# A change to a kernel

A Trainium2 kernel in raw Bass. Each change is traced through the code before it is run; then its result is given, and at the end why.

## The inputs

From the reference program:

~~~python
D_MODEL = 1024
BATCH = 1
SEQ = 1024
DEPTH = 1
DEC_BATCH = 8
DEC_SEQ = 16
PAST_LEN = 512
CHUNK = 64
Q_BLOCK = 128
EPS = 1e-6
D_FF = 2816
MLA_HEADS = 8
Q_LORA = 384
KV_LORA = 256
NOPE_DIM = 64
ROPE_DIM = 32
MLA_V_DIM = 64
ROPE_THETA = 10000.0
FOX_HEADS = 8
FOX_HEAD_DIM = 64
FOX_W = FOX_HEADS * FOX_HEAD_DIM
MIX_W = MLA_HEADS * MLA_V_DIM + FOX_W
IN_COLS = Q_LORA + KV_LORA + ROPE_DIM + 3 * FOX_W + FOX_HEADS
kernel_name = "mla_fox_macaron_streaming_step"
_drawn_inputs = setup_inputs
def setup_inputs(seed: int = 0) -> dict:
    key = jax.random.key(seed)
    ks = jax.random.split(key, 32)
    f32 = jnp.float32
    def nrm(k, shape, scale=1.0):
        return jax.random.normal(k, shape, f32) * scale
    def gain(k, n):
        return 1.0 + 0.02 * jax.random.normal(k, (DEPTH, n), f32)
    return {
        "x_prompt": nrm(ks[0], (BATCH, SEQ, D_MODEL)),
        "x_sample": nrm(ks[1], (DEC_BATCH, DEC_SEQ, D_MODEL)),
        "cache_mla_ckv": nrm(ks[2], (DEPTH, DEC_BATCH, PAST_LEN, KV_LORA)),
        "cache_mla_krope": nrm(ks[3], (DEPTH, DEC_BATCH, PAST_LEN, ROPE_DIM)),
        "cache_fox_k": nrm(ks[4], (DEPTH, DEC_BATCH, PAST_LEN, FOX_HEADS, FOX_HEAD_DIM)),
        "cache_fox_v": nrm(ks[5], (DEPTH, DEC_BATCH, PAST_LEN, FOX_HEADS, FOX_HEAD_DIM)),
        "cache_fox_logf": jax.nn.log_sigmoid(3.0 + nrm(ks[6], (DEPTH, DEC_BATCH, PAST_LEN, FOX_HEADS))),
        "g_ffn1_pre": gain(ks[7], D_MODEL),
        "g_ffn1_post": gain(ks[8], D_MODEL),
        "w_ffn1_gu": nrm(ks[9], (DEPTH, D_MODEL, 2 * D_FF), D_MODEL ** -0.5),
        "w_ffn1_down": nrm(ks[10], (DEPTH, D_FF, D_MODEL), D_FF ** -0.5),
        "g_mix_pre": gain(ks[11], D_MODEL),
        "g_mix_post": gain(ks[12], D_MODEL),
        "w_in": nrm(ks[13], (DEPTH, D_MODEL, IN_COLS), D_MODEL ** -0.5),
        "b_forget": 3.0 + 0.1 * nrm(ks[14], (DEPTH, FOX_HEADS)),
        "g_q_latent": gain(ks[15], Q_LORA),
        "w_q_up": nrm(ks[16], (DEPTH, Q_LORA, MLA_HEADS * (NOPE_DIM + ROPE_DIM)), Q_LORA ** -0.5),
        "g_kv_latent": gain(ks[17], KV_LORA),
        "w_kv_up": nrm(ks[18], (DEPTH, KV_LORA, MLA_HEADS * (NOPE_DIM + MLA_V_DIM)), KV_LORA ** -0.5),
        "w_out": nrm(ks[19], (DEPTH, MIX_W, D_MODEL), MIX_W ** -0.5),
        "g_ffn2_pre": gain(ks[20], D_MODEL),
        "g_ffn2_post": gain(ks[21], D_MODEL),
        "w_ffn2_gu": nrm(ks[22], (DEPTH, D_MODEL, 2 * D_FF), D_MODEL ** -0.5),
        "w_ffn2_down": nrm(ks[23], (DEPTH, D_FF, D_MODEL), D_FF ** -0.5),
    }
def setup_inputs(seed=0):
    import zlib
    import numpy as np
    out = dict(_drawn_inputs(seed))
    spreads = {}
    factors = {'g_ffn1_pre': 3.283,
     'g_ffn1_post': 4.945,
     'g_mix_post': 11.92,
     'g_q_latent': 8.0,
     'g_kv_latent': 3.02,
     'g_ffn2_pre': 21.505,
     'g_ffn2_post': 34.792,
     'cache_fox_logf': 4.089}
    for name, (base, spread) in spreads.items():
        noise = np.random.default_rng([zlib.crc32(name.encode()), seed]).standard_normal(out[name].shape)
        drawn = base * np.exp(spread * noise) if base else spread * noise
        out[name] = __import__('jax').numpy.asarray(drawn.astype(out[name].dtype))
    for name, factor in factors.items():
        out[name] = (out[name] * factor).astype(out[name].dtype)
    return out
~~~

## The kernel

This version passes the check below. Parts that the changes do not touch are left out, as marked.

~~~python
import numpy as np
import concourse.bass as bass
from concourse import mybir
from contextlib import ExitStack
F32, F32R, BF16 = mybir.dt.float32, mybir.dt.float32r, mybir.dt.bfloat16
ACT, ALU, AX = mybir.ActivationFunctionType, mybir.AluOpType, mybir.AxisListType
P = 128
D = 1024
KD = D // P
SEQ, DECB, DECT, PAST = 1024, 8, 16, 512
T = SEQ + DECB * DECT
TT = T // P
# ... lines 13 to 17 left out
class Tools:
# ... lines 19 to 22 left out
    def __exit__(self, *e):
        if self.sems and e[0] is None:
# ... lines 25 to 41 left out
def split_product(pe, out, w_hi, w_lo, x_hi, x_lo, first, last):
    pe.matmul(out, w_hi, x_hi, start=first, stop=False)
# ... lines 44 to 59 left out
class Boundary:
    def __init__(self, k, name, acc, acc_ready, ident, post, pre, buffers, flips, turned, groups=(TT,), order=tuple(range(TT)), dve_adds=0):
        self.acc, self.acc_ready, self.ident, self.turned = acc, acc_ready, ident, turned
        self.post, self.pre, self.flips = post, pre, flips
        self.gain, self.resid, self.normed_rows, self.junk = buffers
        self.lag = 2
        self.order = order
        self.at = []
        for g, size in enumerate(groups):
            self.at += [(sum(groups[0:g]), size, j) for j in range(size + (self.lag + 2 if pre else 0))]
        self.steps = len(self.at)
        stats = k.sb(f"{name}_stats", [P, 4, 2, TT])
        self.ssq, self.mean, self.root, self.rstd = [stats[:, n, :, :] for n in range(4)]
        self.gain_in = [k.sem(f"{name}_gain_in{m}") for m in range(2)]
        self.ring = len(self.resid)
        self.resid_in = [k.sem(f"{name}_resid_in{m}") for m in range(self.ring)]
        self.squared, self.mean_ok, self.root_ok, self.rstd_ok, self.normed = [
            [k.sem(f"{name}_{n}_{m}") for m in ("post", "pre")] for n in ("squared", "mean_ok", "root_ok", "rstd_ok", "normed")]
        self.by_dve = dve_adds
        self.summed, self.stored, self.flipped, self.hi_ok, self.lo_ok = [k.sem(f"{name}_{n}") for n in ("summed", "stored", "flipped", "hi_ok", "lo_ok")]
        self.flip_free = self.lo_ok if isinstance(turned, tuple) else self.hi_ok
    def tile(self, s, back):
        base, size, j = self.at[s]
        return base + j - back if 0 <= j - back < size else None
    def row(self, t):
        return self.acc[:, self.order[t], :]
    def stages(self, s):
        return [(m, self.tile(s, back)) for m, back in ((0, 0), (1, self.lag))[0:2 if self.pre is not None else 1] if self.tile(s, back) is not None]
    def load_first(self, sp):
        sp.dma_start(self.gain[0], self.post[0].partition_broadcast(P)).then_inc(self.gain_in[0], 16)
        for t in range(self.ring):
            sp.dma_start(self.resid[t], self.post[2](self.order[t])).then_inc(self.resid_in[t], 16)
        if self.pre is not None:
            sp.dma_start(self.gain[1], self.pre.partition_broadcast(P)).then_inc(self.gain_in[1], 16)
    def load_and_store(self, sp, end=TT, start=0):
        for t in range(start, end):
            sp.wait_ge(self.summed, t + 1)
            sp.dma_start(self.post[3](self.order[t]), self.row(t)).then_inc(self.stored, 16)
            if t + self.ring < TT:
                sp.dma_start(self.resid[t % self.ring], self.post[2](self.order[t + self.ring])).then_inc(self.resid_in[t % self.ring], 16)
        if end == TT:
            sp.wait_ge(self.stored, 16 * TT)
    def act_norm(self, act, s):
        for m, t in self.stages(s):
            if m == 1:
                act.wait_ge(self.summed, t + 1)
                if t >= 2:
                    act.wait_ge(self.flipped, 2 * (t - 2) + 2)
                junk = self.normed_rows[t % 2]
            else:
                self.acc_ready(act, t)
                junk = self.junk
            if t:
                act.wait_ge(self.squared[m], t)
            act.activation(junk, self.row(t), ACT.Square, accum_out=self.ssq[:, m, t:t + 1]).then_inc(self.squared[m], 1)
        for m, t in self.stages(s):
            act.wait_ge(self.mean_ok[m], t + 1)
            act.activation(self.root[:, m, t:t + 1], self.mean[:, m, t:t + 1], ACT.Sqrt).then_inc(self.root_ok[m], 1)
    def act_high(self, act, t):
        for h in range(2):
            act.wait_ge(self.flipped, 2 * t + h + 1)
            if isinstance(self.turned, tuple):
                act.activation(self.turned[0][:, 4 * h:4 * h + 4, self.order[t] * P:self.order[t] * P + P], self.flips(t, h).rearrange("p (k n) -> p k n", k=4), ACT.Copy).then_inc(self.hi_ok, 1)
            else:
                for dst, at, w in self.turned(self.order[t], h):
                    last = act.activation(dst, self.flips(t, h).rearrange("p (k n) -> p k n", k=4)[:, :, at:at + w], ACT.Copy)
                last.then_inc(self.hi_ok, 1)
    def act(self, act, s):
        self.act_norm(act, s)
        if self.pre is not None and self.tile(s, self.lag + 1) is not None:
            self.act_high(act, self.tile(s, self.lag + 1))
    def dve_low(self, dve, t):
        for h in range(2):
            cols = slice(self.order[t] * P, self.order[t] * P + P)
            dve.wait_ge(self.hi_ok, 2 * t + h + 1)
# ... lines 135 to 148 stand in the diff
        for m, t in self.stages(s):
            if t == 0:
                dve.wait_ge(self.gain_in[m], 16)
            if m and t >= 2:
                dve.wait_ge(self.flipped, 2 * (t - 2) + 2)
            dve.wait_ge(self.rstd_ok[m], t + 1)
            dst = self.normed_rows[t % 2] if m else self.row(t)
            dve.scalar_tensor_tensor(dst, self.row(t), self.rstd[:, m, t:t + 1], self.gain[m], ALU.mult, ALU.mult).then_inc(self.normed[m], 1)
        t = self.tile(s, 0)
        if t is not None and t >= TT - self.by_dve:
            self.add(dve, t)
    def add(self, eng, t):
        eng.wait_ge(self.normed[0], t + 1)
        eng.wait_ge(self.resid_in[t % self.ring], 16 * (t // self.ring + 1))
        if t == TT - self.by_dve and t:
            eng.wait_ge(self.summed, t)
        eng.tensor_tensor(self.row(t), self.row(t), self.resid[t % self.ring], ALU.add).then_inc(self.summed, 1)
    def pool(self, pool, t):
        if t < TT - self.by_dve:
            self.add(pool, t)
    def pe(self, pe, t, last_use=lambda t: t - 2):
        pe.wait_ge(self.normed[1], t + 1)
        for h in range(2):
            if last_use(t) >= 0:
                pe.wait_ge(self.flip_free, 2 * last_use(t) + h + 1)
            for c in range(4):
                kk = 4 * h + c
                last = pe.transpose(self.flips(t, h)[:, c * P:c * P + P], self.normed_rows[t % 2][:, kk * P:kk * P + P], self.ident[:, :])
            last.then_inc(self.flipped, 1)
KH = KD // 2
QL, KVL, ROPE, NOPE, VD = 384, 256, 32, 64, 64
H = 8
FW = H * 64
QW = NOPE + ROPE
IN_COLS = QL + KVL + ROPE + 3 * FW + H
FOX_AT = QL + KVL + ROPE
GATE_AT = IN_COLS - H
QC, KC = QL // P, KVL // P
def load_in_group(sp, raw, w_in, columns, loaded):
    src = w_in.rearrange("(k p) n -> p k n", p=P)
    for h in range(2):
        at = 0
        for c0, w in columns:
            sp.dma_start(raw[h][:, :, at:at + w], src[:, h * KH:h * KH + KH, c0:c0 + w]).then_inc(loaded[h], 16)
            at += w
class Latent:
    def __init__(self, nc, base, acc_at, cq, ckv, g_q, g_kv, w_q_up, w_kv_up):
        wide = Region(nc, "latent", base, (3 * QC * H * QW + 2 * KC * D) * 4)
        self.q_hi, self.q_lo = [wide.take(f"q_{n}", [P, QC, H * QW], F32R) for n in ("hi", "lo")]
        self.kv_hi, self.kv_lo = [wide.take(f"kv_{n}", [P, KC, D], F32R) for n in ("hi", "lo")]
        raw_at = wide.at
        q_raw = wide.take("q_raw", [P, QC, H * QW])
        kv_raw = nc.alloc_sbuf_tensor_at("latent_kv_raw", [P, KC, D], F32, offset=raw_at)
        self.weights = [(q_raw[:, :, :], self.q_hi[:, :, :], self.q_lo[:, :, :], w_q_up.rearrange("(k p) n -> p k n", p=P)),
                        (kv_raw[:, :, :], self.kv_hi[:, :, :], self.kv_lo[:, :, :], w_kv_up.rearrange("(k p) n -> p k n", p=P))]
        small = Region(nc, "latent", acc_at + 2 * KH * HALF * 4 + TT * QL * 4, (2 * QL + KVL + 4 * TT * 2) * 4)
        gq_bc, gkv_bc = small.take("gq_bc", [P, QL]), small.take("gkv_bc", [P, KVL])
        self.consts = [(gq_bc[:, :], g_q.partition_broadcast(P)), (gkv_bc[:, :], g_kv.partition_broadcast(P))]
        self.both = [(cq, QL, gq_bc[:, :]), (ckv, KVL, gkv_bc[:, :])]
        stats = small.take("stats", [P, 4, TT, 2])
        self.ssq, self.mean, self.root, self.rstd = [stats[:, n, :, :] for n in range(4)]
        self.junk = small.take("junk", [P, QL])
class InputProjection:
    cols = [[(FOX_AT + n * FW, FW)] for n in range(3)] + [[(0, QL), (GATE_AT, H)], [(QL, KVL + ROPE)]]
    width = [sum(w for _, w in c) for c in cols]
# ... lines 214 to 298 left out
    def tile(self, pe, n, j, w):
        t, opening = self.order[j], isinstance(n, int) and n == 0
        if not opening:
            pe.wait_ge(self.taken, n * TT + (j - self.R + 1))
        elif j >= self.R:
            pe.wait_ge(self.taken, j - self.R + 1)
        for c in range(KD):
            h, kk = divmod(c, KH)
            if j == 0:
                pe.wait_ge(self.lo_ok, n * KD + (c + 1))
            last = split_product(pe, self.prod(j)[:, 0:w], self.xT_hi[:, c, t * P:t * P + P], self.xT_lo[:, c, t * P:t * P + P],
                                 self.hi[h][:, kk, 0:w], self.lo[h][:, kk, 0:w], c == 0, c == KD - 1)
            if j == TT - 1 and c < KD - 1:
                last.then_inc(self.piece_used, 1)
        last.then_inc(self.tile_ok, 1)
# ... lines 314 to 316 left out
NP = 7
P_11, P_66, P_21, P_55, P_43, P_77, P_24 = range(NP)
# ... lines 319 to 336 left out
class Folded:
    def __init__(self, nc, base):
        def part(name, at):
            return nc.alloc_sbuf_tensor_at(f"x_{name}", [P, KH * TH], F32R, offset=base + at)
        self.hi = [part(f"hi{n}", X_HI[n]) for n in range(NP)]
        self.lo = [part(f"lo{n}", X_LO[n]) for n in range(NP)]
        self.raw = [nc.alloc_sbuf_tensor_at(f"x_raw{n}", [P, KH * TH], F32, offset=base + X_LO[n]) for n in range(NP)]
        self.blocks = {(0, 0): self.raw[P_11], (0, 1): self.raw[P_21], (1, 1): self.raw[P_43],
# ... lines 345 to 358 left out
class At:
    def __init__(self, i, n=0):
        self.i, self.n, self.b = i, n, n % 2
        self.first = isinstance(i, int) and 2 * i + n == 0
    def count(self, per, more):
        return self.i * (2 * per) + (self.n * per + more)
    def like(self, per, more):
        return self.i * per + (self.n // 2 * per + more)
    def next(self, by=1):
        return At(self.i, self.n + by)
# ... lines 369 to 373 left out
def feed_forward(nc, tag, ident, acc, acc_at, xT_hi, xT_lo, folded, a_rows, s_rows, t_rows, w_gu, w_down, gu_raw, gu_in, rows_of, entry_pre, exit_post, exit_pre, load_next, follow):
    with Tools(nc, tag) as k:
# ... lines 376 to 381 left out
        for n in range(NP):
# ... lines 383 to 396 left out
        if exit_pre is None:
# ... lines 398 to 400 left out
        made = [k.sem(f"made{n}") for n in range(NP)]
        read = [k.sem(f"read{n}") for n in range(NP)]
# ... lines 403 to 426 left out
        if rows_of:
# ... lines 428 to 437 left out
            entry_gain_in, squared, eps_ok, root_ok, rstd_ok, normed, flipped, turned_ok = [
                k.sem(f"entry_{n}") for n in ("gain_in", "squared", "eps_ok", "root_ok", "rstd_ok", "normed", "flipped", "turned")]
        def place_of(n, c):
            return bank[:, (2 * n + c) % NP, 0:CW[c]]
# ... lines 442 to 449 left out
        if exit_pre is not None:
# ... lines 451 to 458 left out
        tail_steps = range(leave.steps - 5 - (leave.lag + 2 if exit_pre is not None else 0), leave.steps)
        after = follow(k, lambda j: bank[:, (3, 0, 4)[j % 3], :]) if follow is not None else None
        with k.block() as block:
            @block.sync
            def _(sp):
                def gate_up(at):
                    sp.wait_ge(w_lo_ok, at.next(-2).count(NP, NP))
# ... lines 466 to 472 left out
                def pair_weights(i):
                    sp.wait_ge(t_stored, At(i).like(64, 0)) if not isinstance(i, int) or i else None
# ... lines 475 to 483 left out
                def down(n):
                    r, (q, i) = n % RAWS, DOWN_STEP[n]
                    if n < RAWS:
                        sp.wait_ge(made[P_11], 2 * FC)
# ... lines 488 to 498 left out
                    first, second = a_rows[2 * i * P:2 * i * P + P, :], a_rows[2 * i * P + P:2 * i * P + 2 * P, :]
                    if q in (Q_1, Q_2):
                        sp.wait_ge(a_stored[q == Q_2], 32 * (i + 1))
                    main = {Q_1: first[:, 0:HALF], Q_2: second[:, 0:HALF], Q_4: second[:, HALF:SEQ],
                            Q_5: s_rows[0, rows:rows + P, :], Q_6: s_rows[1, rows:rows + P, :], Q_7: s_rows[2, rows:rows + P, :], Q_3: s_rows[3, rows:rows + P, :]}.get(q)
                    if main is not None:
                        sp.dma_start(a_raw[r][:, 0:HALF], main).then_inc(a_in[r], 16)
                    if q in WITH_ROW:
                        sp.dma_start(a_raw[r][:, HALF:HALF + P], (second if q in (Q_2, Q_3) else first)[:, SEQ:T]).then_inc(a_in[r], 16)
# ... lines 508 to 555 left out
                if after is None:
# ... lines 557 to 574 left out
            def _(pool):
                def weight_low(at, n):
                    raw = {P_11: gu_raw[at.b][:, 0:KH, 0:P], P_21: gu_raw[at.b][:, KH:KD, 0:P], P_24: gu_raw[at.b][:, KH:KD, P:2 * P],
                           P_55: sums[0][:, :, :], P_66: sums[1][:, :, :], P_43: sums[2][:, :, :], P_77: gu_raw[at.b][:, 0:KH, P:2 * P]}[n]
                    pool.wait_ge(w_hi_ok, at.count(NP, n + 1))
                    pool.tensor_tensor(w_lo[n][:, :, :], raw, plain(w_hi[n][:, :, :]), ALU.subtract).then_inc(w_lo_ok, 1)
                for n in range(NP):
                    weight_low(At(0), n)
                for n in range(NP):
                    weight_low(At(0, 1), n)
                with pool.Fori(1, FC // 2) as i:
                    for b in range(2):
                        for n in range(NP):
                            weight_low(At(i, b), n)
                for n in range(DOWN_STEPS):
# ... lines 590 to 593 left out
                    if n in NORM_AT and leave.tile(NORM_AT[n], 0) is not None:
# ... lines 595 to 598 left out
            def _(act):
                def weight_high(at, n):
                    raw = {P_11: gu_raw[at.b][:, 0:KH, 0:P], P_21: gu_raw[at.b][:, KH:KD, 0:P], P_24: gu_raw[at.b][:, KH:KD, P:2 * P],
                           P_55: sums[0][:, :, :], P_66: sums[1][:, :, :], P_43: sums[2][:, :, :], P_77: gu_raw[at.b][:, 0:KH, P:2 * P]}[n]
                    if n == P_11:
                        act.wait_ge(gu_in[at.b], at.like(32, 32))
                    if n in (P_55, P_66, P_43, P_77):
                        act.wait_ge(w_sum, at.count(4, {P_55: 1, P_66: 2, P_43: 3, P_77: 4}[n]))
                    if not at.first:
                        act.wait_ge(made[n], at.count(2, 0))
                    act.activation(w_hi[n][:, :, :], raw, ACT.Copy).then_inc(w_hi_ok, 1)
                def keep(at, c):
                    act.wait_ge(made[P_11], at.count(2, c + 1))
                    if not at.first:
                        act.wait_ge(prod_ok, at.count(4, 0))
                    act.activation(gate1[c][:, :], place_of(P_11, c), ACT.Copy).then_inc(read[P_11], 1)
# ... lines 615 to 620 left out
                def tokens_high(c, n):
                    raw = {P_11: folded.block(0, 0, c), P_21: folded.block(0, 1, c), P_43: folded.block(1, 1, c)}.get(n, folded.cols(folded.raw[n], c))
                    if n == P_11 and rows_of:
                        act.wait_ge(turned_ok, (8, 2 * TT)[c])
                    if n in (P_66, P_55, P_77, P_24):
                        act.wait_ge(x_sum, 4 * c + {P_55: 1, P_66: 2, P_24: 4, P_77: 4}[n])
                    act.activation(folded.cols(folded.hi[n], c), raw, ACT.Copy).then_inc(x_hi_ok, 1)
# ... lines 628 to 632 left out
                    if i == 0:
                        act.wait_ge(eps_ok, 1)
                    act.wait_ge(squared, i + 1)
                    act.activation(root[:, i:i + 1], ssq[:, i:i + 1], ACT.Sqrt, bias=eps, scale=1.0 / D).then_inc(root_ok, 1)
                def turned(i):
                    for h in range(2):
                        act.wait_ge(flipped, 2 * i + h + 1)
                        for dst, at, w in folded.pieces(ENTRY_ORDER[i], h):
                            last = act.activation(dst, entry_flip(i, h).rearrange("p (k n) -> p k n", k=KH)[:, :, at:at + w], ACT.Copy)
                        last.then_inc(turned_ok, 1)
                def down_high(n):
                    e, r, (c0, c1) = n % ENTRIES, n % RAWS, columns(n)
                    if n == 0:
                        act.wait_ge(w_lo_ok, NP * FC)
                    if n == 3:
                        for m in (P_21, P_55):
                            act.wait_ge(made[m], 2 * FC)
                    product_free(act, n)
                    act.wait_ge(dn_in[r], 16 * (n // RAWS + 1))
                    act.activation(dn_hi[e][:, :], dn_raw[r][:, :], ACT.Copy).then_inc(dn_hi_ok, 1)
                    act.wait_ge(a_in[r], a_landed(n))
                    act.activation(a_hi[e][:, c0:c1], a_raw[r][:, c0:c1], ACT.Copy).then_inc(a_hi_ok, 1)
                def block_of(at, after):
                    after(0)
                    for c in range(2):
                        keep(at, c)
                    for n in range(1, 4):
                        after(n)
                    for c in range(2):
                        gate_first(at, c)
                    after(4)
                    for c in range(2):
                        gate_second(at, c)
                    for n in range(5, NP):
                        after(n)
                first = At(0)
                if rows_of:
                    for i in range(4):
                        square(i)
                        if i in (1, 2):
                            turned(i - 1)
                    for n in (P_11, P_66, P_21):
                        weight_high(first, n)
                    turned(2)
                    turned(3)
                    square(4)
                    tokens_high(0, P_11)
                    weight_high(first, P_55)
                    square(5)
                    tokens_high(0, P_66)
                    weight_high(first, P_43)
                    turned(4)
                    tokens_high(0, P_21)
                    square(6)
                    weight_high(first, P_77)
                    tokens_high(0, P_55)
                    turned(5)
                    square(7)
                    keep(first, 0)
                    tokens_high(0, P_43)
                    weight_high(first, P_24)
                    turned(6)
                    square(8)
                    tokens_high(0, P_77)
                    turned(7)
# ... lines 698 to 704 stand in the diff
                            keep(first, 0)
                for n in range(NP):
                    tokens_high(1, n)
                gate_first(first, 0)
                gate_second(first, 0)
                keep(first, 1)
                for n in range(4):
                    weight_high(At(0, 1), n)
                gate_first(first, 1)
                weight_high(At(0, 1), 4)
                gate_second(first, 1)
                for n in range(5, NP):
                    weight_high(At(0, 1), n)
                def following(at):
                    return lambda n: weight_high(at.next(), n)
                block_of(At(0, 1), following(At(0, 1)))
                with act.Fori(1, FC // 2 - 1) as i:
                    for b in range(2):
                        block_of(At(i, b), following(At(i, b)))
                block_of(At(0, FC - 2), following(At(0, FC - 2)))
                block_of(At(0, FC - 1), lambda n: down_high(n - 3) if 3 <= n < 6 else None)
                for n in range(3, DOWN_STEPS):
                    down_high(n)
                    if n in NORM_AT:
                        leave.act_norm(act, NORM_AT[n])
                    if n in HIGH_AT:
                        leave.act_high(act, HIGH_AT[n])
                if after is not None:
                    act.wait_ge(leave.stored, 4 * 16)
                    act.wait_ge(leave.normed[1], 4)
                    after.split_high(act, 0)
                for s in tail_steps:
                    leave.act(act, s)
                if after is not None:
                    for n in range(1, after.NG):
                        after.split_high(act, n)
                        if n in (2, 3):
                            after.latent_high(act, n - 2)
                    for j in range(TT):
                        after.square(act, j)
            @block.vector
            def _(dve):
                def weight_sums(at):
                    raw = gu_raw[at.b]
                    gate = [raw[:, 0:KH, 0:P], raw[:, KH:KD, 0:P]]
                    up = [raw[:, 0:KH, P:2 * P], raw[:, KH:KD, P:2 * P]]
                    dve.wait_ge(gu_in[at.b], at.like(32, 32))
                    if not at.first:
                        dve.wait_ge(w_lo_ok, at.count(NP, 0))
                    dve.tensor_tensor(sums[0][:, :, :], up[0], up[1], ALU.add).then_inc(w_sum, 1)
                    dve.wait_ge(w_sum, at.count(4, 1))
                    dve.tensor_tensor(sums[1][:, :, :], sums[0][:, :, :], gate[0], ALU.subtract).then_inc(w_sum, 1)
                    dve.wait_ge(w_sum, at.count(4, 2))
                    dve.tensor_tensor(sums[2][:, :, :], gate[1], sums[1][:, :, :], ALU.subtract).then_inc(w_sum, 1)
                    dve.tensor_tensor(up[0], gate[0], up[0], ALU.subtract).then_inc(w_sum, 1)
                def second(at, c):
                    dve.wait_ge(read[P_11], at.count(2, c + 1))
                    dve.wait_ge(made[P_66], at.count(2, c + 1))
                    dve.tensor_tensor(u2[c][:, :], place_of(P_66, c), gate1[c][:, :], ALU.add).then_inc(read[P_66], 1)
                def gate_first(at, c):
                    dve.wait_ge(made[P_21], at.count(2, c + 1))
                    dve.tensor_tensor(gate1[c][:, :], place_of(P_21, c), gate1[c][:, :], ALU.add).then_inc(read[P_21], 1)
                def fourth(at, c):
                    dve.wait_ge(read[P_66], at.count(2, c + 1))
                    dve.wait_ge(made[P_55], at.count(2, c + 1))
                    dve.tensor_tensor(u4[c][:, :], place_of(P_55, c), u2[c][:, :], ALU.add).then_inc(read[P_55], 1)
                def gate_second(at, c):
                    dve.wait_ge(read[P_55], at.count(2, c + 1))
                    dve.wait_ge(made[P_43], at.count(2, c + 1))
                    dve.tensor_tensor(gate2[c][:, :], place_of(P_43, c), u4[c][:, :], ALU.add).then_inc(read[P_43], 1)
                def up_second(at, c):
                    dve.wait_ge(made[P_77], at.count(2, c + 1))
                    dve.tensor_tensor(u4[c][:, :], place_of(P_77, c), u4[c][:, :], ALU.add).then_inc(up2_ok, 1)
                    dve.tensor_tensor(u2[c][:, :], place_of(P_77, c), u2[c][:, :], ALU.add).then_inc(read[P_77], 1)
                def up_first(at, c):
                    dve.wait_ge(read[P_77], at.count(2, c + 1))
                    dve.wait_ge(made[P_24], at.count(2, c + 1))
                    dve.tensor_tensor(u2[c][:, :], place_of(P_24, c), u2[c][:, :], ALU.add).then_inc(read[P_24], 1)
                def product(at, c, half):
                    col = half * TH + c * CW[0]
                    if c == 0 and half == 1 and not (isinstance(at.i, int) and at.count(1, 0) < 2):
                        dve.wait_ge(s_stored, at.like(64, 0))
                    if half:
                        dve.wait_ge(up2_ok, at.count(2, c + 1))
                        dve.wait_ge(silu2_ok, at.count(2, c + 1))
                    else:
                        dve.wait_ge(read[P_24], at.count(2, c + 1))
# ... lines 792 to 798 stand in the diff
                        lo = folded.cols(folded.lo[n], c)
# ... lines 800 to 810 stand in the diff
                    dve.wait_ge(x_sum, 4 * c + 3)
                    low(P_66)
                    low(P_21)
                    low(P_55)
                    dve.wait_ge(x_sum, 4 * c + 4)
                    low(P_43)
                    low(P_77)
                    low(P_24)
                def norm(i):
                    dve.wait_ge(root_ok, i + 1)
                    dve.reciprocal(rstd[:, i:i + 1], root[:, i:i + 1]).then_inc(rstd_ok, 1)
                    if i == 0:
                        dve.wait_ge(entry_gain_in, 16)
                    dve.wait_ge(rstd_ok, i + 1)
                    dve.scalar_tensor_tensor(rows[i % 4], rows[i % 4], rstd[:, i:i + 1], entry_gain, ALU.mult, ALU.mult).then_inc(normed, 1)
                def down_low(n):
                    e, r, (c0, c1) = n % ENTRIES, n % RAWS, columns(n)
                    dve.wait_ge(a_hi_ok, n + 1)
                    product_free(dve, n)
                    dve.tensor_tensor(a_lo[e][:, c0:c1], a_raw[r][:, c0:c1], plain(a_hi[e][:, c0:c1]), ALU.subtract).then_inc(a_lo_ok, 1)
                def a_sums(i, more=1):
                    for b in range(2):
                        dve.wait_ge(a_stored[b], At(i).like(32, 32 * more))
                    a11, a21, a12, a22 = [a_st[b][:, c:c + HALF] for b in range(2) for c in (0, TH)]
                    dve.tensor_tensor(a22, a21, a22, ALU.add).then_inc(a_sum, 1)
                    dve.tensor_tensor(a21, a11, a21, ALU.subtract).then_inc(a_sum, 1)
                    dve.wait_ge(a_sum, At(i).like(4, 4 * (more - 1) + 1))
                    dve.tensor_tensor(a11, a22, a11, ALU.subtract).then_inc(a_sum, 1)
                    dve.wait_ge(a_sum, At(i).like(4, 4 * (more - 1) + 3))
                    dve.tensor_tensor(a12, a12, a11, ALU.subtract).then_inc(a_sum, 1)
                def w_sums(i):
                    dve.wait_ge(wd_in, At(i).like(16, 16))
                    b11, b12, b21, b22 = [w_raw[:, f, c:c + HALF] for f in range(2) for c in (0, HALF)]
                    dve.tensor_tensor(b11, b12, b11, ALU.subtract).then_inc(d_sum, 1)
                    dve.tensor_tensor(b12, b22, b12, ALU.subtract).then_inc(d_sum, 1)
                    dve.wait_ge(d_sum, At(i).like(4, 1))
                    dve.tensor_tensor(b22, b22, b11, ALU.subtract).then_inc(d_sum, 1)
                    dve.wait_ge(d_sum, At(i).like(4, 3))
                    dve.tensor_tensor(b21, b22, b21, ALU.subtract).then_inc(d_sum, 1)
                def evacuate(q):
                    left, right = slice(0, HALF), slice(HALF, D)
                    for j in range(4):
                        part = bank[:, TILE_BANKS[q][j], :]
                        low_left, low_right, high_left, high_right = acc[:, 4 + j, left], acc[:, 4 + j, right], acc[:, j, left], acc[:, j, right]
                        dve.wait_ge(down_ready, closed(LAST_STEP[q] - 1) + j + 1)
                        before = {Q_2: Q_1, Q_6: Q_1, Q_5: Q_6, Q_3: Q_5, Q_7: Q_5, Q_4: Q_7}.get(q)
                        if before is not None:
                            dve.wait_ge(taken, TAKEN[before] + j + 1)
                        if q == Q_1:
                            last = dve.tensor_copy(low_left, part)
                        elif q == Q_2:
                            last = dve.tensor_tensor(high_left, part, low_left, ALU.add)
                        elif q == Q_6:
                            last = dve.tensor_tensor(low_left, part, low_left, ALU.add)
                        elif q == Q_5:
                            last = dve.tensor_tensor(low_right, part, low_left, ALU.add)
                        elif q == Q_3:
                            last = dve.tensor_tensor(high_right, part, low_right, ALU.add)
                        elif q == Q_7:
                            dve.tensor_tensor(low_right, part, low_right, ALU.add)
                            last = dve.tensor_tensor(low_left, part, low_left, ALU.add)
                        else:
                            last = dve.tensor_tensor(low_left, low_left, part, ALU.subtract)
                        last.then_inc(taken, 1)
                    if q in (Q_2, Q_7):
                        dve.wait_ge(down_ready, closed(LAST_STEP[Q_2 if q == Q_2 else Q_ROW]))
                        dve.tensor_copy(acc[:, PT, left if q == Q_2 else right], bank[:, ROW_BANK, :]).then_inc(taken, 1)
                if rows_of:
                    dve.memset(eps, EPS).then_inc(eps_ok, 1)
                    for i in range(4):
                        norm(i)
                        if i == 1:
                            weight_sums(At(0))
                    def norms(n):
                        for i in {None: (4,), P_66: (5,), P_21: (6,), P_55: (7, 8)}.get(n, ()):
                            norm(i)
                    dve.wait_ge(turned_ok, 8)
# ... lines 888 to 895 stand in the diff
                        step(first, 0)
                tokens_sums(1, first_sums)
                for step in (second, gate_first, fourth):
                    step(first, 1)
                weight_sums(At(0, 1))
                product(first, 0, 1)
                product(first, 0, 0)
                for step in (gate_second, up_second):
                    step(first, 1)
                product(first, 1, 1)
                up_first(first, 1)
                product(first, 1, 0)
                def block_of(at, follows, between=lambda: None):
                    for c in range(2):
                        second(at, c)
                    between()
                    for c in range(2):
                        gate_first(at, c)
                    if follows:
                        weight_sums(follows)
                    for c in range(2):
                        fourth(at, c)
                    for c in range(2):
                        gate_second(at, c)
                    for c in range(2):
                        up_second(at, c)
                    if not follows:
                        for n in range(2):
                            down_low(n)
                    for c in range(2):
                        product(at, c, 1)
                    for c in range(2):
                        up_first(at, c)
                    for c in range(2):
                        product(at, c, 0)
                block_of(At(0, 1), At(0, 2), lambda: w_sums(0))
                with dve.Fori(1, FPAIRS - 1) as i:
                    block_of(At(i, 0), At(i, 1), lambda: a_sums(i, 0))
                    block_of(At(i, 1), At(i, 2), lambda: w_sums(i))
                block_of(At(0, FC - 2), At(0, FC - 1), lambda: a_sums(FPAIRS - 2))
                block_of(At(0, FC - 1), None, lambda: w_sums(FPAIRS - 1))
                EVACUATE_AT = {max(LAST_STEP[q], LAST_STEP[Q_ROW] if q == Q_7 else 0) + 3: q for q in (Q_1, Q_2, Q_6, Q_5, Q_3, Q_7)}
                for n in range(2, DOWN_STEPS):
                    if n == 5:
                        a_sums(FPAIRS - 1)
                    if n in EVACUATE_AT:
                        evacuate(EVACUATE_AT[n])
                    down_low(n)
                    if n in NORM_AT:
                        leave.dve_norm(dve, NORM_AT[n])
                    if n in LOW_AT:
                        leave.dve_low(dve, LOW_AT[n])
                if after is not None:
                    dve.wait_ge(dn_lo_ok, DOWN_STEPS)
                    dve.wait_ge(a_lo_ok, DOWN_STEPS)
                    after.split_low(dve, 0)
                evacuate(Q_4)
                for j, s in enumerate(tail_steps):
                    leave.dve(dve, s)
                    if after is not None:
                        if j == TT - 1:
                            after.split_low(dve, 1)
                        after.take(dve, 0, j)
                if after is not None:
                    assert len(tail_steps) == TT
# ... lines 961 to 971 left out
            def _(pe):
# ... lines 973 to 978 left out
                def weights_ready(at):
                    def ready(n, c):
                        m = 2 * n + c
                        if c == 0:
                            pe.wait_ge(w_lo_ok, at.count(NP, n + 1))
                        if m >= NP:
                            before, cb = divmod(m - NP, 2)
                            pe.wait_ge(read[before], at.count(2, cb + 1))
                        else:
                            before, cb = divmod(m + NP, 2)
                            pe.wait_ge(read[before], at.next(-1).count(2, cb + 1))
                            if isinstance(at.i, int) and m % 2:
                                pe.wait_ge(read[m // 2], at.next(-1).count(2, 2))
                    return ready
                def tokens_ready(n, c):
                    pe.wait_ge(x_lo_ok, NP * c + n + 1)
# ... lines 995 to 1044 left out
                if rows_of:
                    for i in range(5):
                        turn(i)
                    for n in range(NP):
# ... lines 1049 to 1051 left out
                else:
                    for n in range(NP):
                        product(At(0), n, 0, tokens_ready)
                for n in range(NP):
                    product(At(0), n, 1, tokens_ready)
                def block_of(at):
                    for n in range(NP):
# ... lines 1059 to 1068 left out
                if after is not None:
# ... lines 1070 to 1230 left out
def prompt_attention(nc, tag, ident, ident_bf, mask_bf, spin_cols, kdim, scale, loaded, load_count, stage_head, stage_ops, v_of, o_rows, o_at, load_next, stacked=False):
    with Tools(nc, tag) as k:
# ... lines 1233 to 1277 left out
        with k.block() as block:
# ... lines 1279 to 1407 left out
            def _(pe):
# ... lines 1409 to 1414 left out
                def preparation(n, b, step):
                    if stacked and step in SPIN_AT and not isinstance(n, int):
# ... lines 1417 to 1658 left out
def sample_attention(nc, ident, ident_bf, mask_bf, pair_pick, s, cache_ckv, cache_krope, cache_fk, cache_fv, fox_rows, ckv_out, o_rows, prompt_rows, prompt_loaded, keys_in, tri, ones, logf, q_decay, k_decay):
    with Tools(nc, "dec") as k:
# ... lines 1661 to 1708 left out
        with k.block() as block:
# ... lines 1710 to 1821 left out
            def _(pe):
# ... lines 1823 to 1831 left out
                def transpose_keys(i2, b, last_stream=None):
                    pe.wait_ge(keys_in[b], i2 * (16 * LOADS) + 16 * LOADS)
                    act_at, dve_at = i2 * (2 * len(act_flips)) + b * len(act_flips), i2 * (2 * len(dve_flips)) + b * len(dve_flips)
                    for g, (what, c, _) in enumerate(flips):
                        to = bank[flip_at[g]]
                        if g == 2 and last_stream is not None:
# ... lines 1838 to 1853 left out
                def score(i2, b, last_stream=None):
# ... lines 1855 to 1864 left out
                    if last_stream is not None:
# ... lines 1866 to 1982 left out
def output_projection(nc, tag, ident, w_out, raw, raw_at, w_at, ring_at, folded, acc, post, pre, load_next):
    with Tools(nc, tag) as k:
# ... lines 1985 to 2001 left out
        leave = Boundary(k, "exit", acc, row_made, ident, post, pre, (*buffers, place[3].take("exit_junk", [P, D])[:, :]),
# ... lines 2003 to 2085 left out
def layer(nc, x_prompt, x_sample, cache_ckv, cache_krope, cache_fk, cache_fv, cache_logf, g1_pre, g1_post, w1_gu, w1_down,
# ... lines 2087 to 2090 left out
    a_rows = [nc.dram_tensor(f"a_rows{n}", [FF, T], F32, kind="Internal").ap() for n in range(2)]
# ... lines 2092 to 2194 left out
def kernel(**inputs):
# ... lines 2196 to 2233 left out
    return tuple(results)
~~~

## The check

Each version is built for the chip and then run in the instruction-level simulator with its race detector on. The run must end, and the outputs must be finite and agree with the reference within bounds. A version can fail by a data race, a semaphore race, a deadlock, NaN or inf, wrong values, a read of memory that it has not written, or a refusal by the build. The simulator fills memory that was never written with NaN and refuses most reads of bytes that still belong to an earlier tile. The race detector takes semaphore waits and drains, with what follows from them, as order. Queue order serves between TensorE's matmuls and transposes, except in the row-tile case below; on another engine it does not order a compute instruction's write after an earlier compute instruction's read, whatever the distance. It also counts as data races, when nothing orders them, two engines on one PSUM bank and 32-partition quadrant, reads included; two matmuls from different row tiles of one tiling mode into one bank and quadrant; and two Pool instructions in which different Q7 cores both read or both write the same 16 partitions, the cores being counted from each operand's start partition. A wait on an engine's compute instruction covers its earlier compute instructions. Most reads of SBUF or PSUM bytes last written under another tensor's name are refused, padding included.

## Change 1, to the kernel above

~~~diff
--- before.py
+++ after.py
@@ -135,14 +135,14 @@
             dve.tensor_tensor(self.turned[1][:, 4 * h:4 * h + 4, cols], self.flips(t, h).rearrange("p (k n) -> p k n", k=4),
                               plain(self.turned[0][:, 4 * h:4 * h + 4, cols]), ALU.subtract).then_inc(self.lo_ok, 1)
     def dve(self, dve, s):
-        self.dve_norm(dve, s, self.tile(s, self.lag + 2) if self.pre is not None and isinstance(self.turned, tuple) else None)
-    def dve_norm(self, dve, s, low=None):
+        self.dve_norm(dve, s)
+        if self.pre is not None and isinstance(self.turned, tuple) and self.tile(s, self.lag + 1) is not None:
+            self.dve_low(dve, self.tile(s, self.lag + 1))
+    def dve_norm(self, dve, s):
         for m, t in self.stages(s):
             factor = 1.0 if m else self.post[1]
             dve.wait_ge(self.squared[m], t + 1)
             dve.tensor_scalar(self.mean[:, m, t:t + 1], self.ssq[:, m, t:t + 1], 1.0 / (D * factor ** 2), EPS / factor ** 2, ALU.mult, ALU.add).then_inc(self.mean_ok[m], 1)
-        if low is not None:
-            self.dve_low(dve, low)
         for m, t in self.stages(s):
             dve.wait_ge(self.root_ok[m], t + 1)
             dve.reciprocal(self.rstd[:, m, t:t + 1], self.root[:, m, t:t + 1]).then_inc(self.rstd_ok[m], 1)
@@ -698,7 +698,9 @@
                     tokens_high(0, P_24)
                     turned(8)
                 else:
-                    for n in range(NP):
+                    tokens_high(0, P_11)
+                    weight_high(first, P_11)
+                    for n in range(1, NP):
                         weight_high(first, n)
                         tokens_high(0, n)
                         if n == 2:
@@ -792,7 +794,7 @@
                         dve.wait_ge(silu1_ok, at.count(2, c + 1))
                     up, gate = (u4, gate2) if half else (u2, gate1)
                     dve.tensor_tensor(a_st[at.b][:, col:col + CW[c]], up[c][:, :], gate[c][:, :], ALU.mult).then_inc(prod_ok, 1)
-                def tokens_sums(c, after=lambda n: None):
+                def tokens_sums(c, after=lambda n: None, raw_first=False):
                     b11, b21, b12, b22 = [folded.block(half, h, c) for half in range(2) for h in range(2)]
                     t1, t2, t3, t4 = [folded.cols(folded.raw[n], c) for n in (P_55, P_66, P_77, P_24)]
                     def low(n):
@@ -800,11 +802,14 @@
                         dve.wait_ge(x_hi_ok, NP * c + n + 1)
                         dve.tensor_tensor(lo, folded.cols(folded.raw[n], c), plain(folded.cols(folded.hi[n], c)), ALU.subtract).then_inc(x_lo_ok, 1)
                         after(n)
+                    if raw_first:
+                        low(P_11)
                     dve.tensor_tensor(t1, b12, b11, ALU.subtract).then_inc(x_sum, 1)
                     dve.wait_ge(x_sum, 4 * c + 1)
                     dve.tensor_tensor(t2, b22, t1, ALU.subtract).then_inc(x_sum, 1)
                     after(None)
-                    low(P_11)
+                    if not raw_first:
+                        low(P_11)
                     dve.wait_ge(x_sum, 4 * c + 2)
                     dve.tensor_tensor(t4, b21, t2, ALU.subtract).then_inc(x_sum, 1)
                     dve.tensor_tensor(t3, b22, b12, ALU.subtract).then_inc(x_sum, 1)
@@ -888,8 +893,7 @@
                     tokens_sums(0, norms)
                     dve.wait_ge(turned_ok, 2 * TT)
                 else:
-                    weight_sums(At(0))
-                    tokens_sums(0)
+                    tokens_sums(0, lambda n: weight_sums(At(0)) if n is None else None, raw_first=True)
                 first = At(0)
                 def first_sums(n):
                     for step in {None: (second, gate_first, fourth, gate_second), P_11: (up_second,), P_66: (up_first,)}.get(n, ()):
~~~

### Trace

1. The diff, hunk by hunk.
 - `Boundary.dve` / `dve_norm`: `dve_low` moves from between the mean and reciprocal loops, at `lag + 2`, to after the norm, at `lag + 1`. It touches `turned[1]`, `flips`, `hi_ok` and `lo_ok`.
 - ACT, `else` branch: `tokens_high(0, P_11)` now precedes `weight_high(first, P_11)`, and the loop starts at 1. It touches `x_hi_ok`, `w_hi_ok`, `hi[P_11]` and `w_hi[P_11]`.
 - `tokens_sums` signature: new parameter `raw_first`.
 - `tokens_sums` body: with `raw_first`, `low(P_11)` goes ahead of the `t1` sum. It touches `folded.raw[P_11]`, `folded.lo[P_11]`, `x_lo_ok` and `x_sum`.
 - DVE, `else` branch: `weight_sums(At(0))` becomes the callback at `after(None)`, and `raw_first=True` is passed.

2. Boundary trips. With one group of 9, `lag` = 2 and `pre` set, steps run 0 to 12. `tile(s, 3)` gives tile 0 at s=3, tile 4 at s=7 and tile 8 at s=11; step 12 gives None. Where `turned` is a tuple, all nine tiles still get a low part, and `lo_ok` still ends at 18. `dve_low(t)` waits `hi_ok` at `2 * t + h + 1`. ACT supplies that in the same step s=t+3, after `act_norm(act, s)`. Could that be a cycle? `act_norm(s)` needs `mean_ok` and earlier sums and flips, and DVE issues its whole `dve_norm(s)` before `dve_low`. `act_high(t)` needs `flipped`, whose transpose needs `normed[1]` of t, issued at step t+2. The PE's default `flip_free` wait is for tile t-2, whose low part is at step t+1. No cycle appears in the printed lines.

3. The tail of the first feed-forward, where `after.take(dve, 0, j)` follows `leave.dve(dve, s)`. The assert makes the tail nine steps long. The constructor of `leave` is left out. If its groups are 4 and 5, the low part of tile 4+i falls at j=i+3, after i+3 takes. Could the PE be stuck on `taken` before that transpose? The PE order is left out. A product using that tile must follow its transpose, so if the projection order matches, the last earlier product is 3+i. With a ring of three it waits for `taken` at i+1, already reached. Under that reading no deadlock follows, and for tile 8 the low part is at j=7, before `split_low(dve, 1)` at j=8.

4. PSUM in the moved `dve_low`. Could DVE read `flips(t, h)` beside ACT or PE? The `hi_ok` wait stands directly before each half's subtraction, and PE reuse waits `flip_free`, which is `lo_ok` for a tuple. Both protections moved with the call. The bank map is left out, but the waits for a given flip are unchanged.

5. ACT order in the `else` branch. `tokens_high(0, P_11)` reads `folded.block(0, 0, 0)`. With `rows_of` false it has no `turned_ok` wait, and it had none before. Only the `gu_in` wait inside `weight_high` no longer stands ahead of it, and that wait belongs to `gu_raw`. `x_hi_ok` reaches 1 at this instruction, which is what `NP * c + n + 1` asks for c=0, n=0. `w_hi_ok` still reaches 1 after P_11, and Pool's `at.count(NP, n + 1)` asks for 1. Counts close. `keep(first, 0)` comes after n=2, with the P_11 operands already produced, so it is not starved by the swap.

6. The callback. `after(None)` is called once in `tokens_sums`, and the other calls pass n from `low`. So `lambda n: weight_sums(At(0)) if n is None else None` runs the weight sums once. They wait `gu_in` and then `w_sum` at 1 and 2, incremented by their own instructions. ACT's `weight_high(first, P_66)` waits `w_sum` 2. DVE gets there after `low(P_11)`, which needs only `x_hi_ok` 1 from ACT's very first instruction, so there is no cycle. P_66 tokens need `x_sum` 2, issued before the callback. This closes.

7. The early `low(P_11)`: which bytes does it write? `self.lo` places part `lo{n}` at `X_LO[n]`, and `self.raw[n]` is `nc.alloc_sbuf_tensor_at(f"x_raw{n}", ..., offset=base + X_LO[n])`. So `lo[P_11]` and `raw[P_11]` are the same bytes, and the subtraction is done in place: it replaces the raw block by its low remainder, under the name of the `lo` tensor.

8. Who reads that raw block afterwards? `b11` is `folded.block(0, 0, c)`, and `self.blocks = {(0, 0): self.raw[P_11], ...` makes it that same storage. `tokens_high` confirms the meaning by using `folded.block(0, 0, c)` as P_11's raw. With c=0 the new DVE order is:
 - wait `x_hi_ok` ≥ 1, then write `cols(lo[P_11], 0)`, incrementing `x_lo_ok` to 1;
 - `dve.tensor_tensor(t1, b12, b11, ALU.subtract)`, reading the same columns.
In the old order `t1` read `b11` first and `low(P_11)` came after `x_sum` 1 and `t2`. The move crosses a read that needed the raw value.

9. Does anything order the write before the `t1` read? Between the two stand only `after(n)`, which does nothing for n = P_11, and no wait. No DVE wait on `x_lo_ok` is present. The `x_hi_ok` wait precedes the writer, so it covers ACT's read, not DVE's own write. The Trainium skill's VectorE page says the DRAIN does not make a same-engine read-after-write safe and that a semaphore is needed. The check too takes only waits and drains as order on this engine. This is an unordered read-after-write on `X_LO[P_11]`, met on every schedule.

10. Consequences beyond order. Even with an order, `b11` would hold the low remainder, so `t1` = b12 minus nearly zero, and `t2`, `t4` and the P_55, P_66 and P_24 operands would be wrong. The bytes would also be read as `x_raw0` after a write as `x_lo0`, which the check refuses. Both sit at the same `t1` instruction as the race.

11. The remaining calls. `tokens_sums(1, first_sums)` has `raw_first` false and keeps the old order, so columns c=1 are sound. The `rows_of` branch passes `norms` and keeps it too. The fault lives in the second feed-forward's c=0 pass.

12. Weighing. The boundary move and the ACT swap close on their waits and counts, apart from unseen lines. The early `low(P_11)` overwrites a live operand, certain on all schedules. Of its three faces, the missing order between two adjacent DVE instructions is forecast to be reported first. The refusal of the stale name is the near alternative, and wrong values would only show if neither stopped the run.

Verdict before the run: it fails with a data race (chance of passing: 3 in 100).

### Result

The version failed with a data race.

~~~text
RaceCondition: Single-core race (core 0)
READ(x_raw0_90) without proper synchronization with prior op WRITE(x_lo0_83) which is DVE instruction #1605, but this READ is only synchronized with DVE instructions through #1604.
Prior Instruction I-15501 : DVE TensorTensor wait:S[ffn2_x_hi_ok]>=1 out=[dt.float32r@x_lo0_83_set:[[2304, 128], [1, 1024]]] in=[dt.float32@x_raw0_90_set:[[2304, 128], [1, 1024]], dt.float32@x_hi0_76_set:[[2304, 128], [1, 1024]]] op=AluOpType.subtract  update:S[ffn2_x_lo_ok]++1
Current Instruction I-15502 : DVE TensorTensor out=[dt.float32@x_raw3_93_set:[[2304, 128], [1, 1024]]] in=[dt.float32@x_b12_97_set:[[2304, 128], [1, 1024]], dt.float32@x_raw0_90_set:[[2304, 128], [1, 1024]]] op=AluOpType.subtract  update:S[ffn2_x_sum]++1
~~~

## Trying a fix

Steps 7 to 9 found this: I-15501 writes `x_lo0` in place, and I-15502, the `t1` sum, reads the same bytes as `x_raw0` with no wait between. A repair can put `low(P_11)` after `t1` and after the `x_sum` wait that covers it.

~~~diff
--- before.py
+++ after.py
@@ -803,8 +803,8 @@
                         dve.tensor_tensor(lo, folded.cols(folded.raw[n], c), plain(folded.cols(folded.hi[n], c)), ALU.subtract).then_inc(x_lo_ok, 1)
                         after(n)
+                    dve.tensor_tensor(t1, b12, b11, ALU.subtract).then_inc(x_sum, 1)
+                    dve.wait_ge(x_sum, 4 * c + 1)
                     if raw_first:
                         low(P_11)
-                    dve.tensor_tensor(t1, b12, b11, ALU.subtract).then_inc(x_sum, 1)
-                    dve.wait_ge(x_sum, 4 * c + 1)
                     dve.tensor_tensor(t2, b22, t1, ALU.subtract).then_inc(x_sum, 1)
                     after(None)
~~~

`t1` now reads raw `b11`, and `x_sum` at 1 orders the overwrite after it. No printed later sum reads `b11`. `low(P_11)` stays ahead of `t2` and the weight sums, and each count keeps its order. It waits only for `x_hi_ok` 1, from ACT's first token copy, so no cycle forms. The failing run got past the earlier layers; the remaining risk is a hidden fault in the second feed-forward's reordered opening, where left-out layouts matter. Chance of passing: 93 in 100.

The patched version passed the check.

The run confirms that the patched order passes the check; the patched version was not run on a chip. The patch cures the fault: `t1` takes the raw block before the in-place write. It gives up one part of the change, `low(P_11)` ahead of `t1`, but keeps it ahead of `t2` and the weight sums. The Boundary move and the ACT swap passed together with it, and no run tested either alone.

## Why change 1 failed

The deciding rule comes from the message and the Trainium skill's VectorE page: DVE queue order does not make a read-after-write safe. Before change 1, `t1` read `b11` first, and `dve.wait_ge(x_sum, 4 * c + 1)` ordered that read before the overwrite. The code adds that a wait alone would not help, since `b11` would then hold the low remainder. A chip would be harmed too, by a wrong `t1` (not run).

The trace in hindsight. The forecast before the first run was right, and steps 7 to 9 decided it; they hold. The message bears out the second feed-forward named in step 11. Recounted: 9 + 4 = 13 Boundary steps, 0 to 12, for one group of 9, and `lo_ok` ends at 18 where `pre` is set and `turned` is a tuple.

Step 3 rested on left-out lines: the groups of `leave`, the PE order and the ring of three. Step 4 rested on an unseen bank map. The patched version keeps the Boundary move, the ACT swap and the `weight_sums` callback and passes, so those doubts are settled for the simulator. The overwritten value and the stale name of step 10 are other faces of the same fault, and the new order removes both.

To carry over. When an in-place step that turns a raw block into its low part is moved earlier, list every later reader of the raw bytes under any alias, and check that each has read them before the overwrite, and that a wait or a drain orders the read before it.
